# A change to a kernel

A Trainium2 kernel in raw Bass. Each change is traced through the code before it is run; then its result is given, and at the end why.

## The inputs

From the reference program:

~~~python
D_MODEL = 1024
BATCH = 1
SEQ = 1024
DEPTH = 2
N_META = 16
HEAD_DIM = 64
N_Q_HEADS = 16
N_KV_HEADS = 4
Q_PER_KV = N_Q_HEADS // N_KV_HEADS
D_ATTN = N_Q_HEADS * HEAD_DIM
D_KV = N_KV_HEADS * HEAD_DIM
WINDOW = 128
BLOCK = 128
ROPE_THETA = 10000.0
ATTN_SCALE = HEAD_DIM ** -0.5
NEG_INF = -1e30
D_SSM = D_MODEL // 2
SSM_GROUP = 16
N_SSM_GROUPS = D_SSM // SSM_GROUP
SSM_STATE = 64
DT_MIN = 1e-3
DT_MAX = 1e-1
D_FF = 4 * D_MODEL
RMS_EPS = 1e-6
D_IN = D_SSM + D_ATTN + 2 * D_KV + 2 * D_MODEL
kernel_name = "hybrid_s5_swa_sink_gated_block"
_drawn_inputs = setup_inputs
def setup_inputs(seed: int = 0) -> dict:
    key = jax.random.key(seed)
    ks = jax.random.split(key, 24)
    f32 = jnp.float32
    def nrm(k, shape, std):
        return std * jax.random.normal(k, shape, f32)
    G, N, C = N_SSM_GROUPS, SSM_STATE, SSM_GROUP
    a_im_init = math.pi * jnp.arange(N, dtype=f32)[None, None, :]
    return {
        "x": nrm(ks[0], (BATCH, SEQ, D_MODEL), 1.0),
        "meta_tokens": nrm(ks[1], (N_META, D_MODEL), 1.0),
        "norm_mix_pre": 1.0 + nrm(ks[2], (DEPTH, D_MODEL), 0.02),
        "norm_mix_post": 1.0 + nrm(ks[3], (DEPTH, D_MODEL), 0.02),
        "norm_mlp_pre": 1.0 + nrm(ks[4], (DEPTH, D_MODEL), 0.02),
        "norm_mlp_post": 1.0 + nrm(ks[5], (DEPTH, D_MODEL), 0.02),
        "w_in": nrm(ks[6], (DEPTH, D_MODEL, D_IN), D_MODEL ** -0.5),
        "ssm_a_re": -0.5 + nrm(ks[7], (DEPTH, G, N), 0.01),
        "ssm_a_im": a_im_init + nrm(ks[8], (DEPTH, G, N), 0.01),
        "ssm_log_dt": jax.random.uniform(ks[9], (DEPTH, G), f32, math.log(DT_MIN), math.log(DT_MAX)),
        "ssm_b_re": nrm(ks[10], (DEPTH, G, N, C), (2.0 * C) ** -0.5),
        "ssm_b_im": nrm(ks[11], (DEPTH, G, N, C), (2.0 * C) ** -0.5),
        "ssm_c_re": nrm(ks[12], (DEPTH, G, C, N), 0.5),
        "ssm_c_im": nrm(ks[13], (DEPTH, G, C, N), 0.5),
        "ssm_d": nrm(ks[14], (DEPTH, G, C), 1.0),
        "w_glu": nrm(ks[15], (DEPTH, D_SSM, D_SSM), D_SSM ** -0.5),
        "b_glu": nrm(ks[16], (DEPTH, D_SSM), 0.01),
        "attn_sinks": nrm(ks[17], (DEPTH, N_Q_HEADS), 0.5),
        "w_o_ssm": nrm(ks[18], (DEPTH, D_SSM, D_MODEL), D_SSM ** -0.5),
        "w_o_attn": nrm(ks[19], (DEPTH, D_ATTN, D_MODEL), D_ATTN ** -0.5),
        "w_out": nrm(ks[20], (DEPTH, D_MODEL, D_MODEL), D_MODEL ** -0.5),
        "w_up": nrm(ks[21], (DEPTH, D_MODEL, D_FF), D_MODEL ** -0.5),
        "w_down": nrm(ks[22], (DEPTH, D_FF, D_MODEL), D_FF ** -0.5),
    }
def setup_inputs(seed=0):
    import zlib
    import numpy as np
    out = dict(_drawn_inputs(seed))
    spreads = {}
    factors = {'norm_mix_post': 3.07,
     'norm_mlp_pre': 8.975,
     'norm_mlp_post': 9.74,
     'ssm_a_re': 64.0,
     'b_glu': 8.0,
     'attn_sinks': 8.0}
    for name, (base, spread) in spreads.items():
        noise = np.random.default_rng([zlib.crc32(name.encode()), seed]).standard_normal(out[name].shape)
        drawn = base * np.exp(spread * noise) if base else spread * noise
        out[name] = __import__('jax').numpy.asarray(drawn.astype(out[name].dtype))
    for name, factor in factors.items():
        out[name] = (out[name] * factor).astype(out[name].dtype)
    return out
~~~

## The kernel

This version passes the check below. Parts that the changes do not touch are left out, as marked.

~~~python
from contextlib import ExitStack
import numpy as np
import concourse.bass as bass
from concourse import mybir
P = 128
D = 1024
SEQ = 1024
NMETA = 16
DEPTH = 2
KD = D // P
L = SEQ + NMETA
NC3 = 3
CW = 348
LP = NC3 * CW
# ... lines 15 to 27 left out
DFF = 4 * D
EPS = 1e-6
SCALE = HD ** -0.5
KEYS = 288
KOFF = 144
NEG = -1e30
# ... lines 34 to 40 stand in the diff
ALU = mybir.AluOpType
ACT = mybir.ActivationFunctionType
AX = mybir.AxisListType
ds = bass.ds
def a_use(s):
    if s < 16:
        return 1 + s // 2 if s % 2 == 0 else None
    if s < 32:
# ... lines 49 to 63 stand in the diff
        base = (nc.sbuf_base + 31) // 32 * 32
        def at(name, shape, off, dt=F32):
# ... lines 66 to 71 stand in the diff
        WHI, WLO = at("w_hi", [P, 2, KD, P], 5 * TL + 2048, F32R), at("w_lo", [P, 2, KD, P], 5 * TL + 4096, F32R)
        M0 = 5 * TL + 6144
        ident = at("ident", [P, P], M0)
        ones = at("ones", [P, P], M0 + 128)
        gains = at("gains", [P, DEPTH, 4, KD], M0 + 256)
# ... lines 77 to 82 left out
        MT = at("m_tiles", [P, 4, LP], M1)
# ... lines 84 to 113 left out
        nv, ny, nt, rstd = (at(f"n_{k}", [P, LP], 2 * TL + i * LP) for i, k in enumerate(("v", "y", "t", "rstd")))
        sqr = at("sq_ring", [P, 2, LP], 2 * TL + 4 * LP)
        nx = at("n_x", [P, 2, LP], 2 * TL + 6 * LP)
# ... lines 117 to 130 left out
        PA = ctx.enter_context(nc.psum_tensor("ps_a", [P, 3, 512], F32))
        PB = ctx.enter_context(nc.psum_tensor("ps_b", [P, 3, 512], F32))
# ... lines 133 to 139 left out
        xd = dram("x_spill", (KD, P, LP))
# ... lines 141 to 143 left out
        def sem(name):
            return ctx.enter_context(nc.semaphore(name))
# ... lines 146 to 150 left out
        strip_done = sem("strip_done")
        free_a = sem("free_a")
        free_b = sem("free_b")
        init_tr = sem("init_tr")
        x_ready = sem("x_ready")
        sq_ready = sem("sq_ready")
        sq_used = sem("sq_used")
        stat_done = sem("stat_done")
        var_done = sem("var_done")
        rs0_done = sem("rs0_done")
        hx_ready = sem("hx_ready")
        hx_hi = sem("hx_hi")
# ... lines 163 to 169 stand in the diff
        u_stored = [sem("u_stored0"), sem("u_stored1")]
        rot_ready = sem("rot_ready")
        rope_done = sem("rope_done")
        pool_init = sem("pool_init")
        v_ready = sem("v_ready")
# ... lines 175 to 214 left out
        hid_ready = sem("hid_ready")
        relu_done = sem("relu_done")
        acc_done = sem("acc_done")
        passed = sem("passed")
# ... lines 219 to 232 left out
        def v3(t):
            return t.rearrange("p (c w) -> p c w", c=NC3)
        def pset(s):
            return PA if a_use(s) is not None else PB
        @block.sync
        def _(sp):
# ... lines 239 to 242 left out
            for l in range(DEPTH):
                for i in range(4):
                    sp.dma_start(gains[:, l, i, :], norms[i][l].rearrange("(k p) -> p k", p=P), allow_slow_non_contiguous=True).then_inc(const_loaded, 16)
# ... lines 246 to 249 left out
            sp.dma_start(WRAW[:, 0, :, :], W["w_in"][0:D, 0:P].rearrange("(k p) c -> p k c", p=P)).then_inc(w_loaded[0], 16)
            with sp.Fori(0, DEPTH) as l:
                S = l * STRIPS
                def strip(s, par, rows, row0, col0, ks):
                    sp.wait_ge(w_split, s + 1)
                    sp.sem_inc(passed, 1)
# ... lines 256 to 258 left out
                def tables():
                    sp.wait_ge(h_ready, l * 16 + 8)
# ... lines 261 to 279 left out
                sp.wait_ge(x_stored, 16 * (KD + 16 * l))
                for k in range(2):
                    sp.wait_ge(u_stored[k], 16 * (2 * l + 2) + 16)
                sp.sem_inc(passed, 1)
                coef_loads(l * NB)
                def attention_loads(i, last=False):
# ... lines 286 to 289 left out
                    sp.sem_inc(passed, 1)
# ... lines 291 to 295 left out
                    sp.sem_inc(passed, 1)
                    for t in range(CT):
                        sp.dma_start(Mtoe[CG * t:CG * t + CG, :, CG * t:P], Gs[0:CG, :, 0:P - CG * t]).then_inc(toe_loaded, 16)
                    if not last:
# ... lines 300 to 302 left out
                attention_loads(NB - 1, last=True)
                with sp.Fori(0, 4) as i:
                    for par in range(2):
                        strip(S + S_OA + 2 * i + par, par, W["w_oa"], l * D, (2 * i + par) * P, KD)
                with sp.Fori(0, 2) as i:
                    for par in range(2):
                        strip(S + S_GLU + 2 * i + par, par, W["w_glu"], l * 512, (2 * i + par) * P, 4)
# ... lines 310 to 319 stand in the diff
                                  q * D + (2 * i + par) * P, KD)
                    with sp.Fori(0, 4) as i:
# ... lines 322 to 327 stand in the diff
            pe.sem_inc(strip_done, 2)
            pe.sem_inc(sq_used, 2)
            pe.sem_inc(tr_done, 1)
            pe.wait_ge(const_loaded, 16 * 14)
            pe.wait_ge(xtok_loaded, 16 * (NBLK + 1))
            for k in range(KD):
                ps, fr = (PA, free_a) if k % 2 == 0 else (PB, free_b)
                pe.wait_ge(fr, k // 2 + 1)
                for n in range(NBLK):
# ... lines 337 to 352 stand in the diff
                    for c in range(NC3):
                        mm = pe.matmul(PA[:, c, 0:CW], ones[:, :], MT[:, 0, c * CW:(c + 1) * CW], start=True, stop=True)
                    mm.then_inc(stat_done, 1)
                def ksteps(ps, par, ks, rh, rl, k0, total, waits=None):
                    for k in ks:
                        if waits:
                            waits(k)
                        for t, (w, r) in enumerate(((WHI, rh), (WHI, rl), (WLO, rh))):
                            for c in range(NC3):
                                mm = pe.matmul(ps[:, c, 0:CW], w[:, par, k, :], r[:, k0 + k, c * CW:(c + 1) * CW],
                                               start=(k == 0 and t == 0), stop=(k == total - 1 and t == 2))
                    return mm
                def take(s_static, s, i2):
                    pe.wait_ge(w_split, S + s + 3)
                    if a_use(s_static) is not None:
                        pe.wait_ge(free_a, A + a_use(s_static) + i2 + 1)
                    else:
                        pe.wait_ge(free_b, B + b_use(s_static) + i2 + 1)
                def strips(s0, n, total, rh, rl, extra=0, waits=None):
                    with pe.Fori(0, n // 2) as i:
# ... lines 373 to 379 stand in the diff
                    ps = pset(S_V + par)
                    for n in range(NBLK + 1):
                        t0 = NMETA + n * P if n < NBLK else 0
                        dst = ps[:, n // 4, (n % 4) * P:(n % 4 + 1) * P]
                        for k in range(KD):
                            for t, (w, r) in enumerate(((WHI, HH), (WHI, HL), (WLO, HH))):
                                mm = pe.matmul(dst, r[:, k, t0:t0 + P], w[:, par, k, :],
                                               start=(k == 0 and t == 0), stop=(k == KD - 1 and t == 2))
                    mm.then_inc(strip_done, 1)
                pe.wait_ge(stage_qk, l * 9 + 1)
                pe.wait_ge(free_b, B + 8 + 1)
                pe.sem_inc(passed, 1)
# ... lines 392 to 397 left out
                pe.sem_inc(passed, 1)
# ... lines 399 to 404 left out
                pe.sem_inc(passed, 1)
# ... lines 406 to 440 left out
                def banks_free(un):
# ... lines 442 to 444 left out
                    pe.sem_inc(passed, 1)
# ... lines 446 to 476 left out
                def s5_c(b):
                    pe.wait_ge(s5_scan, b + 1)
                    pe.wait_ge(toe_loaded, 128 * (b + 1))
                    pe.sem_inc(passed, 1)
# ... lines 481 to 489 left out
                pe.sem_inc(passed, 1)
                def attention(i, first=False):
                    b = l * NB + i
                    for u8 in range(8):
# ... lines 494 to 499 left out
                        gi = u8 // 2
                        if u8 % 2 == 0:
                            pe.wait_ge(w_split, S + S_G + gi + 4 * i + 3)
                            pe.wait_ge(free_a, A + 9 + gi + 4 * i + 1)
                            ksteps(PA, gi % 2, range(0, 4), HH, HL, 0, KD)
                        else:
                            ksteps(PA, gi % 2, range(4, 8), HH, HL, 0, KD).then_inc(strip_done, 1)
# ... lines 507 to 515 left out
                        if not (first and u8 == 0):
                            pv(un - 1, (kv - 1) % NKV)
                        transposes(un, ev.get(u8) if u8 else None)
                attention(0, first=True)
# ... lines 520 to 524 left out
                pe.wait_ge(y_out, l * 32 + 33)
                pe.sem_inc(passed, 1)
                strips(S_OA, 8, KD, HH, HL, waits=lambda k: pe.wait_ge(ys_ready, l * KD + k + 1))
                zl = BL[:, 4:8, :]
                strips(S_GLU, 4, 4, BL, zl, waits=lambda k: pe.wait_ge(z_ready, l * 4 + k + 1))
# ... lines 530 to 543 stand in the diff
                ps, fr, u0 = (PA, free_a, A) if n % 2 == 0 else (PB, free_b, B)
                pe.wait_ge(fr, u0 + n // 2 + 1)
                for k in range(KD):
                    mm = pe.transpose(ps[:, k // 4, (k % 4) * P:(k % 4 + 1) * P],
                                      X[:, k, NMETA + n * P:NMETA + (n + 1) * P], ident[:, :])
                mm.then_inc(out_tr, 1)
        @block.scalar
        def _(act):
            for k in range(2):
                act.sem_inc(u_stored[k], 16)
            act.sem_inc(g_stored, 16)
            def w_high(s, par):
                s2 = s[1]
                act.wait_ge(w_loaded[par], 16 * (s2 + 1))
                act.wait_ge(strip_done, s[0] + 1)
                act.activation(WHI[:, par, :, :], WRAW[:, par, :, :], ACT.Copy).then_inc(w_hi, 1)
            w_high((0, 0), 0)
            act.wait_ge(const_loaded, 16 * 14)
            act.activation(bgluh[:, :, :], bglu[:, :, :], ACT.Copy, scale=0.5)
            act.wait_ge(pool_init, 1)
            for k in range(KD):
                ps, fr = (PA, free_a) if k % 2 == 0 else (PB, free_b)
                act.wait_ge(init_tr, k + 1)
                act.activation(X[:, k, NMETA:L].rearrange("p (c w) -> p c w", c=2), ps[:, 0:2, :], ACT.Copy)
                act.activation(X[:, k, 0:NMETA], ps[:, 2, 0:NMETA], ACT.Copy).then_inc(fr, 1)
# ... lines 569 to 574 stand in the diff
                def nxt(s, i):
# ... lines 576 to 609 stand in the diff
                        act.wait_ge(strip_done, S + S_U + par + 2 * i + 3)
                        act.activation(v3(ut[:, :]), pset(par)[:, :, 0:CW], ACT.Copy).then_inc(freed(par), 1)
                        act.drain()
                        act.wait_ge(u_stored[par], 16 * (2 * l + i) + 16)
                        act.activation(ust[:, par, :, :], ut[:, 0:L].rearrange("p (j t) -> p t j", t=CT),
                                       ACT.Copy).then_inc(u_copied, 1)
# ... lines 616 to 621 left out
                act.activation(T2p[:, 16:32], T1p[:, 112:128], ACT.Sin, scale=-1.0, bias=float(np.pi / 2)).then_inc(s5_e[1], 1)
                with act.Fori(0, 5) as i:
                    for par in range(2):
                        nxt(S_Q + par, i)
                        act.wait_ge(strip_done, S + S_Q + par + 2 * i + 3)
                        act.wait_ge(rope_done, l * 10 + 2 * i + par + 1)
                        for qd in range(4):
                            o, r = 32 * qd, 32 * (qd ^ 1)
                            act.activation(v3(rot[o:o + 32, :]), pset(par)[r:r + 32, :, 0:CW], ACT.Copy).then_inc(rot_ready, 1)
                act.wait_ge(pool_init, l * 5 + 6)
                for par in range(2):
                    nxt(S_V + par, 0)
                    act.wait_ge(strip_done, S + S_V + par + 3)
                    ps = pset(par)
# ... lines 636 to 639 left out
                    mm.then_inc(freed(par), 1)
# ... lines 641 to 658 left out
                act.activation(pt_sb[0:NMETA, 0, 0:2, :], PT[0][0:NMETA, 0:256].rearrange("p (a b) -> p a b", a=2),
                               ACT.Copy).then_inc(m0_done[5], 1)
# ... lines 661 to 673 left out
                def attention(i, first=False, last=False):
                    b = l * NB + i
                    for u8 in range(8):
# ... lines 677 to 686 left out
                        gi = u8 // 2
# ... lines 688 to 695 left out
                        if u8 == 0:
                            act.wait_ge(s5_pe, 3 * b + 1)
                            for ri in range(2):
                                for g2 in range(2):
                                    src = PS[0][NS * g2:NS * g2 + NS, ri * P:(ri + 1) * P].rearrange(
                                        "q (p g c) -> q p g c", p=4, g=2)[:, :, g2, :]
                                    mm = act.activation(Cc[NS * g2:NS * g2 + NS, :, ri, :], src, ACT.Copy,
                                                        scale=1.0 - 2.0 * ri)
# ... lines 704 to 706 left out
                        elif u8 == 3:
# ... lines 708 to 711 left out
                            act.activation(Min[:, :, :, :].rearrange("q p r w -> q (p r w)").rearrange("q (c w) -> q c w", c=2),
                                           PB[:, 0:2, :], ACT.Copy).then_inc(s5_ev, 1)
# ... lines 714 to 733 left out
                act.wait_ge(strip_done, S + 31 + 3)
                act.wait_ge(y_out, l * 32 + 33)
                act.sem_inc(passed, 1)
                with act.Fori(0, KD) as k:
                    act.activation(HH[:, ds(k, 1), :], QY[:, ds(k, 1), :], ACT.Copy).then_inc(ys_hi, 1)
                with act.Fori(0, 4) as i:
# ... lines 740 to 742 left out
                    act.activation(MT[:, 2, 0:L].rearrange("p (j t) -> p j t", t=CT),
                                   X[:, ds(i, 1), 0:L].rearrange("p o (t j) -> p (o j) t", t=CT), ACT.Square).then_inc(ge[0], 1)
                    act.wait_ge(ge[2], l * 4 + i + 1)
                    act.activation(MT[:, 3, 0:L], MT[:, 2, 0:L], ACT.Tanh, scale=0.7978845608028654).then_inc(ge[3], 1)
                    act.wait_ge(ev_f, l * EVF + i + 1)
                    act.activation(BL[:, ds(i, 1), :], X[:, ds(4 + i, 1), :], ACT.Copy, scale=0.5).then_inc(ev_hi, 1)
                with act.Fori(0, 2) as i:
                    for par in range(2):
                        nxt(S_GLU + par, i)
                        act.wait_ge(strip_done, S + S_GLU + par + 2 * i + 3)
                        act.activation(v3(MT[:, 2, :]), pset(par)[:, :, 0:CW], ACT.Tanh, scale=0.5,
                                       bias=bgluh[:, ds(l, 1), ds(2 * i + par, 1)].rearrange("p a b -> p (a b)")
                                       ).then_inc(freed(par), 1)
                        act.wait_ge(ev_f, l * EVF + 4 + 2 * i + par + 1)
                        act.activation(XR[:, ds(2 * i + par, 1), :], MT[:, 3:4, :], ACT.Copy, scale=0.25).then_inc(ev_hi, 1)
                with act.Fori(0, 4) as i:
                    for par in range(2):
                        nxt(S_OS + par, i)
                        act.wait_ge(ev_f, l * EVF + 8 + 2 * i + par + 1)
                        act.activation(BH[:, ds(2 * i + par, 1), :], MT[:, 3:4, :], ACT.Copy, scale=0.5).then_inc(ev_hi, 1)
                act.wait_ge(mg_ready, l * KD + KD)
                act.sem_inc(passed, 1)
                with act.Fori(0, 4) as i:
                    for par in range(2):
                        nxt(S_OUT + par, i)
                        act.wait_ge(strip_done, S + S_OUT + par + 2 * i + 3)
                        act.wait_ge(mix_acc, l * 16 + 2 * i + par + 1)
# ... lines 770 to 789 stand in the diff
                            act.activation(BH[:, ds(2 * i + par, 1), :], MT[:, 3:4, :], ACT.Copy).then_inc(ev_hi, 1)
                    with act.Fori(0, 4) as i:
                        for par in range(2):
                            nxt(S_FF + 8 + par, i + 8 * q)
                            if last:
                                t = 2 * i + par
                                if par == 0:
                                    act.wait_ge(free_a, A + a_use(S_FF + 8) + 8 * q + i + 2)
                                else:
                                    act.wait_ge(free_b, B + b_use(S_FF + 9) + 8 * q + i + 2)
                                act.wait_ge(mix_acc, l * 16 + 8 + t + 1)
                                act.activation(MT[:, 1:2, :], X[:, ds(t, 1), :], ACT.Square).then_inc(mix_sq, 1)
# ... lines 802 to 815 stand in the diff
                    act.wait_ge(out_stored[n % 2], 16 * (n // 2))
                ps, fr, u0 = (PA, free_a, DEPTH * A_PER + A_INIT) if n % 2 == 0 else (PB, free_b, DEPTH * B_PER + B_INIT)
                act.activation(OT[:, n % 2, :].rearrange("p (c w) -> p c w", c=2), ps[:, 0:2, :], ACT.Copy).then_inc(fr, 1)
                act.wait_ge(fr, u0 + n // 2 + 2)
                act.dma_start(out[n * P:(n + 1) * P, :], OT[:, n % 2, :]).then_inc(out_stored[n % 2], 16)
            for k in range(2):
                act.wait_ge(out_stored[k], 16 * (NBLK // 2))
            act.wait_ge(x_stored, 16 * (KD + 16 * DEPTH))
            act.wait_ge(g_stored, 16 * (16 * DEPTH) + 16)
            act.wait_ge(y_stored, 128 * NB * DEPTH + 128)
            for k in range(2):
                act.wait_ge(u_stored[k], 16 * 2 * DEPTH + 16)
        @block.vector
        def _(dve):
# ... lines 830 to 836 stand in the diff
            dve.sem_inc(hid_ready, 1)
            dve.sem_inc(pv_done, 1)
            def w_low(s, par):
                dve.wait_ge(w_hi, s + 1)
                dve.tensor_tensor(WLO[:, par, :, :], WRAW[:, par, :, :], WHI[:, par, :, :].bitcast(F32),
                                  ALU.subtract).then_inc(w_split, 1)
            def split_low(lo, src, hi, scale, done):
                dve.scalar_tensor_tensor(out=lo, in0=src, scalar=scale, in1=hi.bitcast(F32), op0=ALU.mult,
                                         op1=ALU.subtract).then_inc(done, 1)
            w_low(0, 0)
            dve.wait_ge(const_loaded, 16 * 14)
            with dve.Fori(0, DEPTH) as l:
                S = l * STRIPS
# ... lines 850 to 888 stand in the diff
                dve.wait_ge(tab_loaded, 64 * (l + 1))
                dve.sem_inc(passed, 1)
                def rope(par, i, s0, tile, dst):
                    w_low(S + s0 + par + 1 + 2 * i, (par + 1) % 2)
                    dve.drain()
                    dve.wait_ge(rot_ready, 4 * (l * 10 + tile + 1))
                    dve.tensor_tensor(v3(rt1[:, :]), pset(par)[:, :, 0:CW], v3(cosb[:, :]), ALU.mult).then_inc(freed(par), 1)
                    dve.tensor_tensor(rt2[:, :], rot[:, :], sinb[:, :], ALU.mult)
                    dve.drain()
                    for o, c0, c1 in dst:
                        mm = dve.tensor_tensor(o, rt1[:, c0:c1], rt2[:, c0:c1], ALU.add)
                    mm.then_inc(rope_done, 1)
                with dve.Fori(0, 4) as i:
                    for par in range(2):
                        rope(par, i, S_Q, 2 * i + par, [(QY[:, ds(2 * i + par, 1), :].rearrange("p o w -> p (o w)"), 0, LP)])
                dve.wait_ge(x_stored, 16 * (KD + 16 * l))
# ... lines 905 to 937 left out
                def attention(i, first=False):
                    for u8 in range(8):
# ... lines 940 to 943 left out
                        for g in range(4):
                            dve.wait_ge(scores_done, 4 * un + g + 1)
                            dve.scalar_tensor_tensor(out=s_sb[:, g, :], in0=PS[g % 2][:, 0:KEYS], scalar=SCALE,
                                                     in1=mask[:, :], op0=ALU.mult, op1=ALU.add).then_inc(stt_done, 1)
# ... lines 948 to 955 left out
                        if u8 % 2 == 1:
                            gi = u8 // 2
# ... lines 958 to 982 left out
                with dve.Fori(0, 4) as i:
                    for par in range(2):
                        w_low(S + S_OA + par + 1 + 2 * i, (par + 1) % 2)
                        t = 2 * i + par
                        dve.wait_ge(strip_done, S + S_OA + t + 3)
                        dve.wait_ge(gate_loaded[par], 16 * (l * 8 + i + 1))
                        dve.scalar_tensor_tensor(out=QY[:, ds(t, 1), :].rearrange("p o (c w) -> p (o c) w", c=NC3),
                                                 in0=v3(MT[:, par, :]), scalar=1.0, in1=pset(par)[:, :, 0:CW],
                                                 op0=ALU.add, op1=ALU.mult).then_inc(freed(par), 1)
# ... lines 992 to 998 left out
                    dve.tensor_tensor(tk(MT[:, 2, 0:L]), tk(MT[:, 2, 0:L]), yr, ALU.mult).then_inc(ge[2], 1)
                    dve.wait_ge(ge[3], l * 4 + i + 1)
                    dve.scalar_tensor_tensor(out=xz, in0=tk(MT[:, 3, 0:L]), scalar=1.0, in1=yr,
                                             op0=ALU.add, op1=ALU.mult).then_inc(ev_f, 1)
                    dve.wait_ge(ev_hi, l * EVH + i + 1)
                    split_low(BL[:, ds(4 + i, 1), :], X[:, ds(4 + i, 1), :], BL[:, ds(i, 1), :], 0.5, z_ready)
                with dve.Fori(0, 2) as i:
                    for par in range(2):
# ... lines 1007 to 1009 left out
                        if par == 0:
                            dve.wait_ge(free_a, A + a_use(S_GLU) + i + 2)
                        else:
                            dve.wait_ge(free_b, B + b_use(S_GLU + 1) + i + 2)
                        dve.scalar_tensor_tensor(out=MT[:, 3:4, :], in0=MT[:, 2:3, :], scalar=1.0, in1=X[:, ds(4 + k, 1), :],
                                                 op0=ALU.add, op1=ALU.mult).then_inc(ev_f, 1)
                        dve.wait_ge(ev_hi, l * EVH + 4 + k + 1)
                        split_low(XR[:, ds(4 + k, 1), :], MT[:, 3:4, :], XR[:, ds(k, 1), :], 0.25, z2_ready)
                with dve.Fori(0, 4) as i:
                    for par in range(2):
                        t = 2 * i + par
                        w_low(S + S_OS + par + 1 + 2 * i, (par + 1) % 2)
                        dve.wait_ge(strip_done, S + S_OS + t + 3)
                        dve.wait_ge(gate_loaded[par], 16 * (l * 8 + 4 + i + 1))
                        dve.scalar_tensor_tensor(out=v3(MT[:, 2, :]), in0=v3(MT[:, par, :]), scalar=1.0,
                                                 in1=pset(par)[:, :, 0:CW], op0=ALU.add, op1=ALU.mult).then_inc(freed(par), 1)
                        dve.drain()
                        dve.tensor_tensor(MT[:, 3:4, :], MT[:, 2:3, :], QY[:, ds(t, 1), :], ALU.add).then_inc(ev_f, 1)
                        dve.wait_ge(ev_hi, l * EVH + 8 + t + 1)
                        split_low(BL[:, ds(t, 1), :], MT[:, 3:4, :], BH[:, ds(t, 1), :], 0.5, mg_ready)
# ... lines 1030 to 1042 stand in the diff
                    dve.sem_inc(passed, 1)
                    with dve.Fori(0, 4) as i:
                        for par in range(2):
                            t = 2 * i + par
                            w_low(S + S_FF + 8 + par + 1 + 2 * i + 16 * q, (par + 1) % 2)
                            dve.wait_ge(strip_done, S + S_FF + 8 + t + 16 * q + 3)
                            xt = X[:, ds(t, 1), :].rearrange("p o (c w) -> p (o c) w", c=NC3)
                            dve.tensor_tensor(xt, xt, pset(par)[:, :, 0:CW], ALU.add).then_inc(freed(par), 1)
                post_norm(1, 3, 3)
        @block.gpsimd
        def _(pool):
            def await_(s, v):
# ... lines 1055 to 1060 stand in the diff
            pool.drain()
            pool.sem_inc(pool_init, 1)
            def tt(o, a, b, op):
                return pool.tensor_tensor(o, a, b, op)
            def cmul(o, x, re_b, im_b, t1, t2, op=ALU.subtract):
                tt(t1, x, re_b, ALU.mult)
                tt(t2, x, im_b, ALU.mult)
                pool.drain()
                return tt(o, t1, t2[:, :, ::-1] if len(t2.shape) == 3 else t2[:, :, ::-1, :], op)
            with pool.Fori(0, DEPTH) as l:
                await_(h_ready, l * 16 + 8)
                await_(x_stored, 16 * (KD + 16 * l))
# ... lines 1073 to 1084 left out
                await_(s5_coef, 64 * (l + 1))
# ... lines 1086 to 1106 left out
                pool.sem_inc(s5_e[0], 1)
                await_(s5_e[1], l + 1)
# ... lines 1109 to 1193 left out
                def batch(i):
# ... lines 1195 to 1202 left out
                    pool.sem_inc(s5_w, 1)
                    await_(s5_ev, 3 * b + 2)
# ... lines 1205 to 1208 left out
                    tt(Gs[0:CG, :, 0:CG], Gs[0:CG, :, 0:CG], tg, ALU.add).then_inc(s5_g, 1)
                    pool.drain()
                    await_(s5_ev, 3 * b + 3)
# ... lines 1212 to 1235 left out
                    pool.sem_inc(s5_scan, 1)
                input_matrices(0)
                with pool.Fori(0, NB - 1) as i:
                    batch(i)
                    await_(toe_loaded, 128 * (l * NB + i + 1))
                    input_matrices(i + 1)
                batch(NB - 1)
                await_(y_stored, 128 * NB * (l + 1) + 128)
                await_(y_out, l * 32 + 33)
                for k in range(4):
                    pool.dma_start(X[:, k, 0:L], yd[k * P:(k + 1) * P, :, :].rearrange("c t j -> c (t j)")).then_inc(yr_loaded, 16)
                await_(g_stored, 16 * 16 * (l + 1) + 16)
                def gate(t, par):
                    pool.dma_start(MT[:, par:par + 1, :], gd[ds(t, 1), :, :].rearrange("o p w -> p o w")).then_inc(gate_loaded[par], 16)
                A, B = l * A_PER + A_INIT, l * B_PER + B_INIT
                for par in range(2):
                    gate(8 + par, par)
                with pool.Fori(1, 4) as i:
                    for par in range(2):
                        await_(free_a if par == 0 else free_b,
                                     (A + a_use(S_OA) if par == 0 else B + b_use(S_OA + 1)) + i + 1)
                        gate(8 + 2 * i + par, par)
                for par in range(2):
                    await_(free_a if par == 0 else free_b,
                                 (A + a_use(S_OA) if par == 0 else B + b_use(S_OA + 1)) + 4 + 1)
                    gate(par, par)
                with pool.Fori(1, 4) as i:
                    for par in range(2):
                        await_(free_a if par == 0 else free_b,
                                     (A + a_use(S_OS) if par == 0 else B + b_use(S_OS + 1)) + i + 1)
                        gate(2 * i + par, par)
                await_(mg_ready, l * KD + KD)
                for j in range(2):
                    if j == 1:
# ... lines 1270 to 1281 stand in the diff
def shape_constants():
    inv = (1.0 / (10000.0 ** (np.arange(0, HD, 2, dtype=np.float32) / HD))).astype(np.float32)
    ang = np.arange(L, dtype=np.float32)[None, :] * inv[:, None]
    cos, sin = np.zeros((P, LP), np.float32), np.zeros((P, LP), np.float32)
    cos[:, :L] = np.tile(np.cos(ang), (4, 1))
# ... lines 1287 to 1314 left out
~~~

## The check

Each version is built for the chip and then run in the instruction-level simulator with its race detector on. The run must end, and the outputs must be finite and agree with the reference within bounds. A version can fail by a data race, a semaphore race, a deadlock, NaN or inf, wrong values, a read of memory that it has not written, or a refusal by the build. The simulator fills memory that was never written with NaN and refuses most reads of bytes that still belong to an earlier tile.

## Change 1, to the kernel above

~~~diff
--- before.py
+++ after.py
@@ -34,7 +34,7 @@
 S_U, S_Q, S_K, S_V, S_G = 0, 4, 12, 14, 16
 S_OA, S_GLU, S_OS, S_OUT, S_FF = 32, 40, 44, 52, 60
 STRIPS = 124
-A_PER, B_PER = 74, 54
+A_PER, B_PER = 73, 55
 A_INIT, B_INIT = 4, 4
 F32 = mybir.dt.float32
 F32R = mybir.dt.float32r
@@ -49,15 +49,15 @@
         return 9 + s - 16
     if s < 60:
         return 25 + (s - 32) // 2 if s % 2 == 0 else None
-    return 41 + (s - 60) // 2 if s % 2 == 0 else None
+    return 40 + (s - 60) // 2 if s % 2 == 0 else None
 def b_use(s):
     if s < 16:
         return (s - 1) // 2
     if s < 60:
         return 8 + (s - 33) // 2
-    return 22 + (s - 61) // 2
+    return 23 + (s - 61) // 2
 EVF, EVH = 16, 48
-A_PRE1, A_POST1, A_PRE2, A_POST2 = 0, 39, 40, 73
+A_PRE1, A_POST1, B_PRE2, A_POST2 = 0, 39, 22, 72
 def build(nc, x, meta, norms, w_in, a_re, a_im, log_dt, b_re, b_im, c_re, c_im, d_skip, w_glu, b_glu, sinks,
           w_o_ssm, w_o_attn, w_out, w_up, w_down, cos_t, sin_t, mask_t, mask0_t, ident_t, out):
     with ExitStack() as ctx:
@@ -66,6 +66,7 @@
             return nc.alloc_sbuf_tensor_at(name, shape, dt, offset=base + 4 * off, align_bytes=4)
         TL = KD * LP
         HH, HL = at("h_hi", [P, KD, LP], 0, F32R), at("h_lo", [P, KD, LP], TL, F32R)
+        XO = at("x_old", [P, KD, LP], TL)
         BH, BL = at("b_hi", [P, KD, LP], 2 * TL, F32R), at("b_lo", [P, KD, LP], 3 * TL, F32R)
         X, XR = at("x_res", [P, KD, LP], 4 * TL), at("z2_split", [P, KD, LP], 4 * TL, F32R)
         WRAW = at("w_raw", [P, 2, KD, P], 5 * TL)
@@ -163,7 +164,8 @@
         h_ready = sem("h_ready")
         mix_sq = sem("mix_sq")
         mix_acc = sem("mix_acc")
-        xo_loaded = [sem("xo_loaded0"), sem("xo_loaded1")]
+        xo_loaded = sem("xo_loaded")
+        post_scaled = sem("post_scaled")
         x_stored = sem("x_stored")
         tab_loaded = sem("tab_loaded")
         u_copied = sem("u_copied")
@@ -310,10 +312,16 @@
                 with sp.Fori(0, 4) as i:
                     for par in range(2):
                         strip(S + S_OS + 2 * i + par, par, W["w_os"], l * 512, (2 * i + par) * P, 4)
+                def x_old(t, strips_done, j):
+                    sp.wait_ge(strip_done, S + strips_done + 2)
+                    sp.wait_ge(x_stored, 16 * ((1 + j) * KD + 16 * l))
+                    sp.sem_inc(passed, 1)
+                    sp.dma_start(XO[:, ds(t, 1), :], xd[ds(t, 1), :, :].rearrange("o p w -> p o w")).then_inc(xo_loaded, 16)
                 with sp.Fori(0, 4) as i:
                     for par in range(2):
                         strip(S + S_OUT + 2 * i + par, par, W["w_out"], l * D, (2 * i + par) * P, KD)
-                with sp.Fori(0, 4) as q:
+                        x_old(2 * i + par, S_OA + 8, 0)
+                def mlp_loads(q, last=False):
                     with sp.Fori(0, 4) as i:
                         for par in range(2):
                             strip(S + S_FF + 16 * q + 2 * i + par, par, W["w_up"], l * D,
@@ -322,6 +330,11 @@
                         for par in range(2):
                             strip(S + S_FF + 16 * q + 8 + 2 * i + par, par, W["w_down"], l * DFF + q * D,
                                   (2 * i + par) * P, KD)
+                            if last:
+                                x_old(2 * i + par, S_FF + 56, 1)
+                with sp.Fori(0, 3) as q:
+                    mlp_loads(q)
+                mlp_loads(3, last=True)
                 strip(S + STRIPS, 0, W["w_in"], (1 - l) * D, 0, KD)
         @block.tensor
         def _(pe):
@@ -337,16 +350,17 @@
                     pe.transpose(ps[:, n // 4, (n % 4) * P:(n % 4 + 1) * P], XT[:, n + 1, k * P:(k + 1) * P], ident[:, :])
                 pe.transpose(ps[:, 2, 0:NMETA], XT[0:NMETA, 0, k * P:(k + 1) * P],
                              ident[0:NMETA, 0:NMETA]).then_inc(init_tr, 1)
+            def pre_stats(q0):
+                for k in range(KD):
+                    pe.wait_ge(sq_ready, q0 + k + 1)
+                    for c in range(NC3):
+                        mm = pe.matmul(PA[:, c, 0:CW], ones[:, :], sqr[:, k % 2, c * CW:(c + 1) * CW],
+                                       start=(k == 0), stop=(k == KD - 1))
+                    mm.then_inc(sq_used, 1)
+            pe.wait_ge(free_a, A_INIT + 1)
+            pre_stats(0)
             with pe.Fori(0, DEPTH) as l:
                 S, A, B = l * STRIPS, l * A_PER + A_INIT, l * B_PER + B_INIT
-                def pre_stats(a, q0):
-                    pe.wait_ge(free_a, A + a + 1)
-                    for k in range(KD):
-                        pe.wait_ge(sq_ready, l * 16 + q0 + k + 1)
-                        for c in range(NC3):
-                            mm = pe.matmul(PA[:, c, 0:CW], ones[:, :], sqr[:, k % 2, c * CW:(c + 1) * CW],
-                                           start=(k == 0), stop=(k == KD - 1))
-                        mm.then_inc(sq_used, 1)
                 def post_stats(a, n):
                     pe.wait_ge(free_a, A + a + 1)
                     pe.wait_ge(mix_acc, l * 16 + n + 1)
@@ -373,7 +387,6 @@
                         for par in range(2):
                             take(s0 + par, extra * 16 + s0 + 2 * i + par, i + extra * 8)
                             ksteps(pset(s0 + par), par, range(total), rh, rl, 0, total, waits).then_inc(strip_done, 1)
-                pre_stats(A_PRE1, 0)
                 strips(S_U, 14, KD, HH, HL, waits=lambda k: pe.wait_ge(h_ready, l * 16 + k + 1))
                 for par in range(2):
                     take(S_V + par, S_V + par, 0)
@@ -530,14 +543,33 @@
                 strips(S_OS, 8, 4, XR, XR[:, 4:8, :], waits=lambda k: pe.wait_ge(z2_ready, l * 4 + k + 1))
                 strips(S_OUT, 8, KD, BH, BL, waits=lambda k: pe.wait_ge(mg_ready, l * KD + k + 1))
                 post_stats(A_POST1, 8)
-                pre_stats(A_PRE2, 8)
-                def quarter(q):
-                    strips(S_FF, 8, KD, HH, HL, extra=q, waits=lambda k: pe.wait_ge(h_ready, l * 16 + 8 + k + 1))
+                take(S_FF, S_FF, 0)
+                pe.wait_ge(free_b, B + B_PRE2 + 1)
+                for k in range(KD):
+                    pe.wait_ge(h_ready, l * 16 + 8 + k + 1)
+                    mm = ksteps(PA, 0, [k], HH, HL, 0, KD)
+                    if k == KD - 1:
+                        mm.then_inc(strip_done, 1)
+                    pe.wait_ge(sq_ready, l * 16 + 8 + k + 1)
+                    for c in range(NC3):
+                        mm = pe.matmul(PB[:, c, 0:CW], ones[:, :], sqr[:, k % 2, c * CW:(c + 1) * CW],
+                                       start=(k == 0), stop=(k == KD - 1))
+                    mm.then_inc(sq_used, 1)
+                def quarter(q, first=False):
+                    if first:
+                        take(S_FF + 1, S_FF + 1, 0)
+                        ksteps(PB, 1, range(KD), HH, HL, 0, KD).then_inc(strip_done, 1)
+                        strips(S_FF + 2, 6, KD, HH, HL)
+                    else:
+                        strips(S_FF, 8, KD, HH, HL, extra=q)
                     strips(S_FF + 8, 8, KD, BH, BL, extra=q,
                            waits=lambda k: pe.wait_ge(hid_ready, l * 32 + q * 8 + k + 2))
-                with pe.Fori(0, 4) as q:
+                quarter(0, first=True)
+                with pe.Fori(1, 4) as q:
                     quarter(q)
                 post_stats(A_POST2, 16)
+                pe.wait_ge(free_a, A + A_PER + 1)
+                pre_stats(l * 16 + 16)
             A, B = DEPTH * A_PER + A_INIT, DEPTH * B_PER + B_INIT
             pe.wait_ge(x_ready, 16 * DEPTH + 1)
             for n in range(NBLK):
@@ -569,6 +601,11 @@
                 act.wait_ge(fr, k // 2 + 2)
                 act.drain()
                 act.dma_start(xd[k], X[:, k, :]).then_inc(x_stored, 16)
+            def square(k, q0):
+                act.wait_ge(sq_used, q0 + k + 1)
+                act.activation(sqr[:, k % 2, :], X[:, k, :], ACT.Square).then_inc(sq_ready, 1)
+            for k in range(KD):
+                square(k, 0)
             with act.Fori(0, DEPTH) as l:
                 S, S2 = l * STRIPS, l * (STRIPS // 2)
                 A, B = l * A_PER + A_INIT, l * B_PER + B_INIT
@@ -576,34 +613,15 @@
                     w_high((S + s + 1 + 2 * i, S2 + (s + 1) // 2 + i), (s + 1) % 2)
                 def freed(s):
                     return free_a if a_use(s) is not None else free_b
-                def squares(q0):
-                    for k in range(KD):
-                        if q0 == 0:
-                            act.wait_ge(x_ready, l * 16 + 1)
-                        else:
-                            act.wait_ge(x_ready, l * 16 + k + 2)
-                        act.wait_ge(sq_used, l * 16 + q0 + k + 1)
-                        act.activation(sqr[:, k % 2, :], X[:, k, :], ACT.Square).then_inc(sq_ready, 1)
-                        if q0 == 8:
-                            store_x(k)
-                def store_x(k):
-                    act.dma_start(xd[k], X[:, k, :]).then_inc(x_stored, 16)
-                    if k + 2 < KD:
-                        old_x(k + 2)
-                def old_x(k):
-                    act.dma_start(MT[:, 2 + k % 2, :], xd[k]).then_inc(xo_loaded[k % 2], 16)
-                def rsqrt0(a):
-                    act.wait_ge(free_a, A + a + 2)
+                def rsqrt0(freed, n):
+                    act.wait_ge(freed, n + 2)
                     act.activation(ny[:, :], nv[:, :], ACT.Ln)
                     act.drain()
                     act.activation(ny[:, :], ny[:, :], ACT.Exp, scale=-0.5).then_inc(rs0_done, 1)
-                def h_high(q0):
-                    for k in range(KD):
-                        act.wait_ge(hx_ready, l * 16 + q0 + k + 1)
-                        act.activation(HH[:, k, :], nx[:, k % 2, :], ACT.Copy).then_inc(hx_hi, 1)
-                squares(0)
-                rsqrt0(A_PRE1)
-                h_high(0)
+                rsqrt0(free_a, A + A_PRE1)
+                for k in range(KD):
+                    act.wait_ge(hx_ready, l * 8 + k + 1)
+                    act.activation(HH[:, k, :], nx[:, k % 2, :], ACT.Copy).then_inc(hx_hi, 1)
                 with act.Fori(0, 2) as i:
                     for par in range(2):
                         nxt(S_U + par, i)
@@ -770,20 +788,19 @@
                         act.activation(v3(MT[:, 1, :]), pset(par)[:, :, 0:CW], ACT.Square).then_inc(mix_sq, 1)
                         act.activation(X[:, ds(2 * i + par, 1), :].rearrange("p o (c w) -> p (o c) w", c=NC3),
                                        pset(par)[:, :, 0:CW], ACT.Copy).then_inc(freed(par), 1)
-                act.wait_ge(x_stored, 16 * (KD + 16 * l))
-                for k in range(2):
-                    old_x(k)
-                rsqrt0(A_POST1)
-                squares(8)
-                rsqrt0(A_PRE2)
-                h_high(8)
+                rsqrt0(free_a, A + A_POST1)
+                for k in range(KD):
+                    act.wait_ge(x_ready, l * 16 + k + 2)
+                    act.activation(HH[:, k, :], X[:, k, :], ACT.Identity,
+                                   scale=gains[:, ds(l, 1), 2, k:k + 1].rearrange("p a b -> p (a b)")).then_inc(hx_hi, 1)
+                    square(k, l * 16 + 8)
+                    act.dma_start(xd[k], X[:, k, :]).then_inc(x_stored, 16)
+                rsqrt0(free_b, B + B_PRE2)
                 def mlp(q, last):
                     with act.Fori(0, 4) as i:
                         for par in range(2):
                             nxt(S_FF + par, i + 8 * q)
-                            act.wait_ge(strip_done, S + S_FF + par + 2 * i + 16 * q + 3)
-                            act.activation(v3(MT[:, 2, :]), pset(par)[:, :, 0:CW], ACT.Relu).then_inc(freed(par), 1)
-                            act.drain()
+                            act.wait_ge(relu_done, l * 32 + q * 8 + 2 * i + par + 1)
                             act.wait_ge(hid_ready, l * 32 + q * 8 + 2 * i + par + 1)
                             act.activation(MT[:, 3, :], MT[:, 2, :], ACT.Square)
                             act.drain()
@@ -802,14 +819,11 @@
                 with act.Fori(0, 3) as q:
                     mlp(q, False)
                 mlp(3, True)
-                act.wait_ge(x_stored, 16 * (2 * KD + 16 * l))
-                act.wait_ge(hid_ready, l * 32 + 33)
-                for k in range(2):
-                    old_x(k)
-                rsqrt0(A_POST2)
+                rsqrt0(free_a, A + A_POST2)
                 for k in range(KD):
                     act.wait_ge(x_ready, l * 16 + 8 + k + 2)
-                    store_x(k)
+                    square(k, l * 16 + 16)
+                    act.dma_start(xd[k], X[:, k, :]).then_inc(x_stored, 16)
             for n in range(NBLK):
                 act.wait_ge(out_tr, n + 1)
                 if n >= 2:
@@ -830,7 +844,6 @@
             dve.sem_inc(w_split, 2)
             dve.sem_inc(free_a, 1)
             dve.sem_inc(free_b, 1)
-            dve.sem_inc(x_ready, 1)
             dve.sem_inc(rope_done, 1)
             dve.sem_inc(stt_done, 2)
             dve.sem_inc(y_out, 1)
@@ -850,39 +863,40 @@
                 A, B = l * A_PER + A_INIT, l * B_PER + B_INIT
                 def freed(s):
                     return free_a if a_use(s) is not None else free_b
-                def rsqrt(r):
-                    dve.tensor_scalar(v3(nv[:, :]), PA[:, :, 0:CW], 1.0 / D, EPS, ALU.mult, ALU.add).then_inc(free_a, 1)
+                def rsqrt(ps, freed, r, rstd):
+                    dve.tensor_scalar(v3(nv[:, :]), ps[:, :, 0:CW], 1.0 / D, EPS, ALU.mult, ALU.add).then_inc(freed, 1)
                     dve.wait_ge(rs0_done, l * 4 + r + 1)
                     dve.scalar_tensor_tensor(out=nt[:, :], in0=nv[:, :], scalar=-0.5, in1=ny[:, :], op0=ALU.mult, op1=ALU.mult)
                     dve.drain()
                     dve.tensor_tensor(nt[:, :], nt[:, :], ny[:, :], ALU.mult)
                     dve.drain()
-                    dve.scalar_tensor_tensor(out=rstd[:, :], in0=nt[:, :], scalar=1.5, in1=ny[:, :], op0=ALU.add, op1=ALU.mult)
+                    dve.scalar_tensor_tensor(out=rstd, in0=nt[:, :], scalar=1.5, in1=ny[:, :], op0=ALU.add, op1=ALU.mult)
                     dve.drain()
                 def gain(i, k):
                     return gains[:, ds(l, 1), i, k:k + 1].rearrange("p a b -> p (a b)")
-                def pre_norm(q0, gi, r):
-                    dve.wait_ge(sq_used, l * 16 + q0 + KD + 2)
-                    rsqrt(r)
-                    for k in range(KD + 1):
-                        if k > 1:
-                            dve.drain()
+                def post_norm(j, gi, r, pre=None):
+                    dve.wait_ge(stat_done, l * 2 + j + 1)
+                    rsqrt(PA, free_a, r, rstd[:, :])
+                    lag = 3
+                    for k in range(KD + (lag if pre is not None else 0)):
                         if k < KD:
-                            dve.scalar_tensor_tensor(out=nx[:, k % 2, :], in0=X[:, k, :], scalar=gain(gi, k), in1=rstd[:, :],
-                                                     op0=ALU.mult, op1=ALU.mult).then_inc(hx_ready, 1)
-                        if k > 0:
-                            dve.wait_ge(hx_hi, l * 16 + q0 + k)
-                            split_low(HL[:, k - 1, :], nx[:, (k - 1) % 2, :], HH[:, k - 1, :], 1.0, h_ready)
-                def post_norm(j, gi, r):
-                    dve.wait_ge(stat_done, l * 2 + j + 1)
-                    rsqrt(r)
-                    for k in range(KD):
-                        dve.scalar_tensor_tensor(out=nx[:, k % 2, :], in0=X[:, k, :], scalar=gain(gi, k), in1=rstd[:, :],
-                                                 op0=ALU.mult, op1=ALU.mult)
+                            dve.scalar_tensor_tensor(out=X[:, k, :], in0=X[:, k, :], scalar=gain(gi, k), in1=rstd[:, :],
+                                                     op0=ALU.mult, op1=ALU.mult).then_inc(post_scaled, 1)
+                        if pre is not None and k >= lag:
+                            t = k - lag
+                            dve.wait_ge(hx_hi, l * 16 + 8 + t + 1)
+                            split_low(HL[:, t, :], X[:, t, :], HH[:, t, :], gain(pre, t), h_ready)
+                dve.wait_ge(sq_used, l * 16 + KD + 2)
+                rsqrt(PA, free_a, 0, rstd[:, :])
+                for k in range(KD + 1):
+                    if k > 1:
                         dve.drain()
-                        dve.wait_ge(xo_loaded[k % 2], 16 * (l * 8 + j * 4 + k // 2 + 1))
-                        dve.tensor_tensor(X[:, k, :], nx[:, k % 2, :], MT[:, 2 + k % 2, :], ALU.add).then_inc(x_ready, 1)
-                pre_norm(0, 0, 0)
+                    if k < KD:
+                        dve.scalar_tensor_tensor(out=nx[:, k % 2, :], in0=X[:, k, :], scalar=gain(0, k), in1=rstd[:, :],
+                                                 op0=ALU.mult, op1=ALU.mult).then_inc(hx_ready, 1)
+                    if k > 0:
+                        dve.wait_ge(hx_hi, l * 16 + k)
+                        split_low(HL[:, k - 1, :], nx[:, (k - 1) % 2, :], HH[:, k - 1, :], 1.0, h_ready)
                 with dve.Fori(0, 2) as i:
                     for par in range(2):
                         w_low(S + S_U + par + 1 + 2 * i, (par + 1) % 2)
@@ -1030,13 +1044,19 @@
                 with dve.Fori(0, 4) as i:
                     for par in range(2):
                         w_low(S + S_OUT + par + 1 + 2 * i, (par + 1) % 2)
-                post_norm(0, 1, 1)
-                pre_norm(8, 2, 2)
+                post_norm(0, 1, 1, pre=2)
+                dve.wait_ge(sq_used, l * 16 + 8 + KD + 2)
+                rsqrt(PB, free_b, 2, MT[:, 0, :])
                 with dve.Fori(0, 4) as q:
                     with dve.Fori(0, 4) as i:
                         for par in range(2):
                             t = 2 * i + par
                             w_low(S + S_FF + par + 1 + 2 * i + 16 * q, (par + 1) % 2)
+                            dve.wait_ge(strip_done, S + S_FF + t + 16 * q + 3)
+                            dve.scalar_tensor_tensor(out=v3(MT[:, 2, :]), in0=pset(par)[:, :, 0:CW], scalar=0.0,
+                                                     in1=v3(MT[:, 0, :]), op0=ALU.max, op1=ALU.mult).then_inc(relu_done, 1)
+                            dve.drain()
+                            dve.sem_inc(freed(par), 1)
                             dve.wait_ge(ev_hi, l * EVH + 16 + q * 8 + t + 1)
                             split_low(BL[:, ds(t, 1), :], MT[:, 3:4, :], BH[:, ds(t, 1), :], 1.0, hid_ready)
                     dve.wait_ge(acc_done, l + 1)
@@ -1055,6 +1075,7 @@
                 pool.wait_ge(s, v)
                 pool.sem_inc(passed, 1)
             pool.sem_inc(mix_acc, 1)
+            pool.sem_inc(x_ready, 1)
             pool.sem_inc(y_stored, 128)
             pool.memset(ones[:, :], 1.0)
             pool.memset(X[:, :, L:LP], 0.0)
@@ -1270,12 +1291,17 @@
                         await_(h_ready, l * 16 + 16)
                         await_(x_stored, 16 * (2 * KD + 16 * l))
                         pool.memset(X[:, :, :], 0.0).then_inc(acc_done, 1)
+                        await_(relu_done, l * 32 + 32)
                     pool.memset(MT[:, 0, :], 0.0)
                     pool.drain()
                     with pool.Fori(0, KD) as t:
                         await_(mix_sq, l * 16 + 8 * j + t + 1)
                         tt(MT[:, 0, :], MT[:, 0, :], MT[:, 1, :], ALU.add).then_inc(mix_acc, 1)
                         pool.drain()
+                    for k in range(KD):
+                        await_(xo_loaded, 16 * (l * 16 + j * 8 + k + 1))
+                        await_(post_scaled, l * 16 + j * 8 + k + 1)
+                        tt(X[:, k, :], X[:, k, :], XO[:, k, :], ALU.add).then_inc(x_ready, 1)
 _INS = ["x", "meta_tokens", "norm_mix_pre", "norm_mix_post", "norm_mlp_pre", "norm_mlp_post", "w_in", "ssm_a_re",
         "ssm_a_im", "ssm_log_dt", "ssm_b_re", "ssm_b_im", "ssm_c_re", "ssm_c_im", "ssm_d", "w_glu", "b_glu",
         "attn_sinks", "w_o_ssm", "w_o_attn", "w_out", "w_up", "w_down"]
~~~

### Trace

1. The diff in order.
 - `A_PER, B_PER` 74/54 become 73/55; `a_use` for s>=60 drops by 1, `b_use` rises by 1; PRE2 statistics move from PA to PB (`B_PRE2`=22), `A_POST2`=72.
 - `XO` is a new fp32 view at offset TL, the same bytes as `HL`.
 - `xo_loaded` becomes one semaphore; `post_scaled` is new.
 - SP: `x_old` loads `xd` into `XO` after each S_OUT strip and after each last w_down strip.
 - PE: `pre_stats(0)` goes before the loop and `pre_stats(l*16+16)` to the end of each layer; the first w_up strip interleaves with the PRE2 statistics.
 - ACT: `square`, `rsqrt0`, HH from X with gain, stores to `xd`; Relu goes away.
 - DVE: `rsqrt` takes a PSUM set and rstd; post_norm in place with lag 3; relu times rstd in `MT[:,2]`.
 - Pool: `x_ready` initial increment, wait on `relu_done`, the residual add into X.

2. Use counts. A side: u/q strips 1..8, G 9..24, OA to OUT 25+(52+6-32)/2=38, POST1 39, FF 40..71, POST2 72: 73 uses. B side: S_OUT+7=59 gives 8+13=21, PRE2 22, FF s=61 gives 23, s=123 gives 54: 55 uses. A use 0 is PRE1, which for layer l+1 is waited as `A + A_PER + 1` at the end of layer l. These agree. Nothing restarts: B use counts of attention lie within 8.. as before.

3. PE start: `pe.wait_ge(free_a, A_INIT + 1)` is 5; DVE gives 1 and the init evacuations 4. Does `init` PE wait on the last? Yes. `square(k,0)` waits `sq_used >= k+1`, initial 2, so k=0,1 run; k=2 needs 3, after PE's k=0. Data of X: ACT writes X, waits on `fr`, drains, then squares. For k=7 `act.wait_ge(fr, k//2+2)` covers its copy. The pad `X[:, :, L:LP]` is zeroed by Pool before `pool_init`, awaited by ACT. `sqr` and `XT` overlap is possible; sqr lies at 2*TL+4*LP. Where XT lies is in left-out lines; in the old code the squares waited `x_ready` 1, which DVE gave at once, and `sq_used`, so the old order relative to init transposes was no stronger than now: ACT waits `init_tr` 8 first, and that covers all XT reads.

4. Layer start on DVE: `sq_used >= l*16+10`: 2+8 for l=0; fine. Layer 1: 26 = 2+8+8+8. `hx_ready` on ACT is `l*8+k+1`; DVE increments hx_ready only in the pre-norm, 8 a layer. `hx_hi` gets 16 a layer: 8 pre, 8 post. `h_ready` 16 a layer. Counts of `rs0_done`: four a layer, r=0..3. ACT `rsqrt0(free_a, A + A_PRE1)` waits A+2: DVE's var write raises free_a to that. Good.
 Is `nx` reuse covered? At k=2, writing nx[0] follows split_low(k=0) with `dve.drain()` at k>1 and hx_hi for k-1=0 waited at k=1. Closed.

5. Post-norm 1. Pool accumulates squares into MT[:,0], mix_acc reaches l*16+9, PE posts stats from MT[:,0] to PA. DVE: `rsqrt(PA, free_a, 1, rstd)`. In place scaling of X: X was written by ACT's copy (freed increments). Does DVE have an order after all X copies? The copies increment free_a/free_b; `free_a` for post stats waits A+40, so all A copies; for B copies (last t=7, free_b), the ACT queue: mix_sq for t=7 is followed by the copy of t=7. DVE waits stat_done, and rs0_done, which ACT's Exp raises in rsqrt0 after a drain, behind the t=7 copy in ACT's queue. With `act.drain()` between Ln and Exp, the copy finished. Closed.

6. Pool add: waits `xo_loaded 16*(l*16+j*8+k+1)` and `post_scaled`, then X+=XO, then `x_ready`. Could xo_loaded 16*(k+1) be met by a mix of two in-flight DMAs? `x_old(t)` loads are issued back to back on SP, paced by `strip`'s w_split wait; the Trainium skill (DMA page) says two DMAs in flight sharing one semaphore let a wait pass before the earlier landed. Between x_old(0) and x_old(1) SP does strip(s+1), whose wait is `w_split >= s+2`, with no wait on xo_loaded. So loads t and t+1 can both be in flight, and 16*(k+1) can be reached by increments of either. The old code had two semaphores split by k%2 and at most one in flight on each. Does the wait for k=0 happen while loads are in flight? Pool's add comes after mix_acc for all eight.

7. When are the loads issued? `x_old` waits strip_done >= S+S_OA+8+2 = strips through OA done, so HL is no longer read. S_OUT strips then run. x_old(7) is issued after strip S_OUT+7, that is after it calls `w_split >= S+60`; the wait is for the weights of strip 59, so before PE computes it. Pool's k=0 wait comes long after in time, but ordering of the semaphore is the question. A detector of semaphore races ("a wait that different increments can meet") would see Pool's wait of 16 satisfiable by DMA 0 or DMA 1's increments, unless order exists.

8. Is the idiom used elsewhere in passing code? `const_loaded` gets many DMAs but is waited at the total 16*14. `x_stored` gets ACT stores for k=0..7 and is waited at 16*(KD+16l), a total. `g_stored`, `toe_loaded`, `yr_loaded`: `toe_loaded` waits 128*(b+1), a batch total. `w_loaded[par]` waits 16*(s2+1), one in flight, since the next load of that parity waits for w_split. `gate_loaded[par]` is one in flight per parity. `u_stored` and `out_stored` are per parity. So the passing code either waits at totals or uses a semaphore per in-flight slot; `xo_loaded[k % 2]` did the latter. Within one queue the Trainium skill says completion is not FIFO per issuing engine, so intermediate totals name no particular DMA. Pool's waits at k=0..6 are intermediate totals of eight.

9. Can anything serialise them? SP between x_old(t) and x_old(t+1): `w_split >= S+S_OUT+t+2`. That needs DVE's w_low, which needs w_hi of the strip, itself needing w_loaded of an earlier weight DMA; none waits on `xo_loaded`. SP waits on no `xo_loaded` count there. The order of x_old(0) and x_old(1) completion is thus open. Pool's wait for k=0 does follow x_old(7)'s issue? Pool waits mix_sq for t=7, which follows PE's strip 59, whose weights came from a DMA issued before x_old(7). So strip 59's weights do not show x_old(7) landed.

10. Other places, briefly. HL overwritten by post_norm lag: split_low(HL[t]) waits hx_hi, itself behind x_ready k, Pool's add that read XO[t]; closed. ACT's Identity scale by gains is the same as DVE's gain; relu(u)*rstd with rstd positive and per column is consistent. MT[:,0] as rstd is written after PE's stats read it, behind stat_done. Pool's memset of MT[:,0] for j=1 waits `relu_done` l*32+32. ACT's Square of MT[:,2] waits `hid_ready` (one initial), then DVE's next relu write needs ACT done: DVE waited ev_hi for t-1 before it. `dve.sem_inc(freed)` after drain is a completion signal. j=1 x_old loads wait strip_done through FF+56+2, all w_up strips done, so HL is free; x_stored 2*KD is total.

11. Weighing. Counts, lifetimes and arithmetic close. The one open place is `await_(xo_loaded, 16 * (l * 16 + j * 8 + k + 1))`, which waits for intermediate values of one semaphore that eight loads raise. No line makes x_old(t+1) wait for x_old(t). The forecast is a semaphore race reported at that wait; the next possible fault is stale XO bytes from the same cause.

Verdict before the run: it fails with a semaphore race (chance of passing: 14 in 100).

### Result

The version failed with a data race.

~~~text
RaceCondition: Single-core race (core 0)
WRITE(x_res_54) without proper synchronization with prior op READ(x_res_54) which is Activation instruction #745, but this WRITE is only synchronized with Activation instructions through #744.
Prior Instruction I-6823 : ACT Activation wait:S[sq_used]>=R[Activation_tmp_6820] out=[dt.float32@sq_ring_102_set+1044:[[2088, 128], [1, 1044]]] in=[dt.float32@x_res_54_set+7308:[[8352, 128], [1, 1044]], 0, 1, 0] func=ActivationFunctionType.Square  update:S[sq_ready]++1
Current Instruction I-10319 :  PL Memset out=[dt.float32@x_res_54_set:[[8352, 128], [1, 8352]]] mode=Const constant=0  update:S[acc_done]++1
~~~

## Trying a fix

Pool's Memset of `X` overwrites block 7 (7308 = 7 * 1044), read by ACT Square #745; only ACT work through #744 is ordered. `h_ready` covers the Identity read through `hx_hi`. The change moved `square(k, l * 16 + 8)` behind it, and the following store on ACT's queue does not make `x_stored` prove the Square complete. The memset needs the Square's own signal: `sq_ready` holds 8 + 16l + 8 = l * 16 + 16 after block 7. Waiting at the memset leaves ACT's order alone.

Steps 8 and 9 raised `xo_loaded` too. Its first seven waits in each eight-load group are intermediate counts. One wait for the group's total replaces them.

~~~diff
--- before.py
+++ after.py
@@ -1290,4 +1290,5 @@
                     if j == 1:
                         await_(h_ready, l * 16 + 16)
+                        await_(sq_ready, l * 16 + 16)
                         await_(x_stored, 16 * (2 * KD + 16 * l))
                         pool.memset(X[:, :, :], 0.0).then_inc(acc_done, 1)
@@ -1299,6 +1300,6 @@
                         tt(MT[:, 0, :], MT[:, 0, :], MT[:, 1, :], ALU.add).then_inc(mix_acc, 1)
                         pool.drain()
+                    await_(xo_loaded, 16 * (l * 16 + j * 8 + KD))
                     for k in range(KD):
-                        await_(xo_loaded, 16 * (l * 16 + j * 8 + k + 1))
                         await_(post_scaled, l * 16 + j * 8 + k + 1)
                         tt(X[:, k, :], X[:, k, :], XO[:, k, :], ALU.add).then_inc(x_ready, 1)
~~~

The `sq_ready` count includes all eight Squares, and its next increment needs a later `x_ready`, hence follows the memset. The total `xo_loaded` wait cannot deadlock: all eight loads depend on strips and splits queued before the norm, and the next group follows stores that need Pool's adds. Counts close in both layers. The remaining risk is a later fault hidden by the early stop, chiefly in left-out buffer overlaps. Chance of passing: 77 in 100.

The patched version passed the check.

The pass confirms that ordering the memset behind the `sq_ready` count clears the report; the patched version was not run on a chip. That line cures the fault. The need for the `xo_loaded` hunk is not shown. Pool's first add of a group now waits for all eight loads instead of its own. The printed lines show no other place to mend.

## Why change 1 failed

A write must be ordered after each earlier read; a DMA that was issued behind the read, with no wait or drain between, does not give that order. Before the change, `pre_norm(8, 2, 2)` waited for `sq_used` at `l * 16 + q0 + KD + 2` before it raised `h_ready`, and PE raises `sq_used` only after `sq_ready`. Nothing orders the pair on a chip either: the skill's page on engine details has engine instructions wait for semaphores in the queue, so the store can likely overtake the waiting square.

The trace in hindsight. No step tested `pool.memset(X[:, :, :], 0.0).then_inc(acc_done, 1)`. Step 10 covered `MT[:,0]`, `HL` and the `x_old` loads, but not who still reads `X` when Pool clears it. Step 4 counted `h_ready` at 16 a layer without asking what its sixteenth increment now proves. The removed `dve.wait_ge(sq_used, l * 16 + q0 + KD + 2)` and the new place of `square(k, l * 16 + 8)` showed it before the run. So step 11 was false in saying that lifetimes close and that `xo_loaded` is the one open place.

Steps 6 to 9 and 11 forecast a semaphore race at the shared `xo_loaded`. The failing run reported none there, although the memset stands behind the first group's eight waits in Pool's program. Step 8 still holds that with several DMAs in flight on one semaphore an intermediate count names no particular one. The patched version waits for the group's total, so it no longer rests on that point.

To carry over. When a change moves a semaphore's increment to an earlier point in the chain, list every wait on it and ask which other reads it used to cover. A DMA issued after an activation on the same queue does not prove that the activation finished.
